# A change to a kernel

A Trainium2 kernel in Tile. Each change is traced through the code before it is run; then its result is given, and at the end why.

## The inputs

From the reference program:

~~~python
D_MODEL = 1024
BATCH = 1
SEQ = 512
DEPTH = 2
CHUNK = 64
Q_BLOCK = 128
PLE_DIM = 256
RMS_EPS = 1e-6
SB_HEADS = 8
SB_HEAD_DIM = 64
SB_WIDTH = SB_HEADS * SB_HEAD_DIM
DA_HEADS = 4
DA_HEAD_DIM = 64
DA_V_DIM = 2 * DA_HEAD_DIM
DA_QK_WIDTH = DA_HEADS * 2 * DA_HEAD_DIM
DA_WIDTH = DA_HEADS * DA_V_DIM
ROPE_THETA = 500000.0
ROPE_DIM = DA_HEAD_DIM // 4
N_GROUPS = 4
EXPERTS_PER_GROUP = 8
N_EXPERTS = N_GROUPS * EXPERTS_PER_GROUP
TOP_K = 2
EXPERT_HIDDEN = 256
MOE_BLOCK = 256
IN_SIZES = (SB_WIDTH, SB_WIDTH, SB_WIDTH, DA_QK_WIDTH, DA_QK_WIDTH, DA_WIDTH, D_MODEL, D_MODEL)
IN_WIDTH = sum(IN_SIZES)
IN_OFFSETS = tuple(int(o) for o in np.cumsum(IN_SIZES)[:-1])
DEPTH_2 = 1
HEAD_DIM = 64
SCALE = HEAD_DIM ** -0.5
NEG_INF = -1e30
EPS = 1e-6
A_GROUPS = ((128, 1), (512, 4), (2048, 16))
A_HEADS_PER_GROUP = 4
A_HEADS = A_HEADS_PER_GROUP * len(A_GROUPS)
A_WIDTH = A_HEADS * HEAD_DIM
A_OUT = A_HEADS_PER_GROUP * HEAD_DIM
LRU_WIDTH = D_MODEL // 2
LRU_C = 8.0
def setup_inputs(seed=0):
    out = dict(first_inputs(seed))
    for name, value in second_inputs(seed + 1).items():
        if name != "x":
            out[name + "_2"] = value
    return out
def setup_inputs(seed=0):
    import zlib
    import numpy as np
    out = dict(_drawn_inputs(seed))
    spreads = {}
    factors = {'b_router_group': 3.354,
     'g_ple': 14.838,
     'lru_ba_2': 42.466,
     'lru_bx_2': 8.0,
     'b_router_expert': 2.726}
    for name, (base, spread) in spreads.items():
        noise = np.random.default_rng([zlib.crc32(name.encode()), seed]).standard_normal(out[name].shape)
        drawn = base * np.exp(spread * noise) if base else spread * noise
        out[name] = jnp.asarray(drawn.astype(out[name].dtype))
    for name, factor in factors.items():
        out[name] = (out[name] * factor).astype(out[name].dtype)
    return out
~~~

## The kernel

This version passes the check below. Parts that the changes do not touch are left out, as marked.

~~~python
import math
from contextlib import ExitStack
import numpy as np
import concourse.bass as bass
import concourse.tile as tile
from concourse import mybir
from concourse.bass import ds
F32 = mybir.dt.float32
F32R = mybir.dt.float32r
BF16 = mybir.dt.bfloat16
I32 = mybir.dt.int32
AF = mybir.ActivationFunctionType
OP = mybir.AluOpType
AX = mybir.AxisListType
PSUM = bass.MemoryType.PSUM
S, D = 512, 1024
EPS = 1e-6
NEG = -1e30
MAGIC = 12582912.0
EARLY = dict(then=0, rope=-30, cut=20, norm=0, trans=0, route=0, fold=0, y=0, gather=0, hs=0, dma=0)
RAW, WHL, NWU = 4, 6, 5
HT = 4
LM, LH, LF = 1, 1, 3
GAT = (-25, -24, -23, -22, -9, -15, -13, -11, -9)
BAT = (-7, -5)
CAT = (40, 2)
ROPE_FREQ = (1.0, 0.1939227432012558, 0.03760603070259094, 0.007292664609849453, 0.0014142135623842478,
             0.00027424818836152554, 5.3182957344688475e-05, 1.0313385246263351e-05)
ROPE_SWAP = [(i + 8) % 16 if i < 16 else i for i in range(32)]
CONST = {}
def _const_array():
    cols = []
    pos = 0
    def put(name, a):
        nonlocal pos
        a = np.asarray(a, np.float32)
        cols.append(a)
        CONST[name] = (pos, a.shape[1])
        pos += a.shape[1]
# ... lines 40 to 46 left out
    put("iota", np.tile(np.arange(256), (128, 1)))
    put("slot", i[:, None] + 128 * np.arange(18)[None, :])
    put("down4", np.tile([4, 3, 2, 1], (128, 1)))
    put("down8", np.tile(np.arange(8, 0, -1), (128, 1)))
    put("d64", np.tile(1984 - 64 * np.arange(32), (128, 1)))
    put("e64", np.tile(64 * np.arange(32), (128, 1)))
# ... lines 53 to 63 left out
def _bucket(d):
    if d < 16:
        return max(d, 0)
    big = np.log(np.float32(d) / np.float32(16)) / np.float32(math.log(2048 / 16)) * np.float32(16)
    return min(16 + int(big), 31)
REL = {}
def _rel_array():
    cols = []
    pos = 0
    for name, n, top, ok, mul in (("c", 639, 511, lambda d: d >= 0, 1), ("a0", 383, 255, lambda d: 0 <= d <= 128, 1),
                                  ("a1", 255, 127, lambda d: d >= 0, 4),
                                  ("a2", 255, 127, lambda d: d >= 0 and d % 4 == 0, 4)):
        a = np.zeros((33, n), np.float32)
        for j in range(n):
            d = top - j
            a[_bucket(d * mul) if ok(d) else 32, j] = 1.0
        cols.append(a)
        REL[name] = (pos, n)
        pos += n
    return np.ascontiguousarray(np.concatenate(cols, 1))
CONST_ARRAY = _const_array()
REL_ARRAY = _rel_array()
class Kern:
    def __init__(self, ctx, tc, A, out, dbg=None, stop=None):
        self.tc, self.nc, self.A, self.out = tc, tc.nc, A, out
        self.dbg, self.stop = dbg or {}, stop
        self.n = 0
        self.const = ctx.enter_context(tc.tile_pool(name="const", bufs=1))
        self.sb = ctx.enter_context(tc.tile_pool(name="sb", bufs=1))
        self.ps = ctx.enter_context(tc.tile_pool(name="ps", bufs=1, space=PSUM))
        self.dr = ctx.enter_context(tc.tile_pool(name="dr", bufs=1, space=bass.MemoryType.DRAM))
        self.ph = None
        ctx.callback(lambda: self.ph.close())
        self.phase("mix")
    PHASES = {"mix": dict(tmp=7, g=4, f16=2, reset=1), "moe": dict(y=1, gs=2, g=4, X=2, hid=2, wu=NWU)}
    def phase(self, name):
        if self.ph is not None:
            self.ph.close()
        self.ph = ExitStack()
        self.n += 1
        self.phsb = self.ph.enter_context(self.tc.tile_pool(name=f"{name}{self.n}", bufs=1, reuse_waits="tile"))
        self.phbufs = dict(self.PHASES[name])
    def ring(self, tag, shape, dt):
        return self.t(tag, shape, dt, bufs={"raw": RAW, "wh": WHL}[tag])
    def t(self, tag, shape, dt=F32, bufs=None):
        self.n += 1
        if tag in self.phbufs:
            return self.phsb.tile(shape, dt, tag=tag, name=f"{tag}_{self.n}", bufs=self.phbufs[tag])
        return self.sb.tile(shape, dt, tag=tag, name=f"{tag}_{self.n}", bufs=bufs)
    BUFS = {"q": 12, "o": 8}
    def F4(self, shape, dt=F32, tag="tmp"):
        return self.t(tag, shape, dt, bufs=self.BUFS.get(tag))
    def small(self, shape, dt=F32):
        return self.t("small", shape, dt, bufs=16)
    def pst(self, tag, shape, bufs):
        self.n += 1
        return self.ps.tile(shape, F32, tag=tag, name=f"{tag}_{self.n}", bufs=bufs)
    def mmps(self, shape):
        return self.pst("mm", shape, 2)
    def cst(self, shape, dt=F32, name=None):
        self.n += 1
        return self.const.tile(shape, dt, name=f"c_{name or ''}{self.n}")
    def consts(self):
        nc = self.nc
        keep = CONST["keep"][1]
        c = self.cst([128, keep], name="all")
        nc.sync.dma_start(c, self.A["const"][:, 0:keep])
        self.c = {k: c[:, a:a + w] for k, (a, w) in CONST.items() if a < keep}
        self.ident = self.c["ident"]
# ... lines 133 to 145 left out
        self.before = self.cst([128, 128], BF16, name="before")
        nc.vector.tensor_copy(self.before, c["before"])
        self.onesb = self.cst([128, 128], BF16, name="onesb")
        nc.vector.tensor_scalar(self.onesb, c["nones"], -1.0, None, op0=OP.mult)
    def rope_tables(self):
# ... lines 151 to 157 left out
        self.trig = self.dr.tile([128, 2, S], F32, name="trig")
        cs = self.F4([128, 2, S])
# ... lines 160 to 178 left out
    def copyH(self, o, i, eng, scale=1.0):
        nc = self.nc
        if eng == "act":
            nc.scalar.activation(o, i, AF.Copy, scale=scale)
        elif isinstance(scale, float) and scale == 1.0:
            nc.vector.tensor_copy(o, i)
        else:
            nc.vector.tensor_scalar(o, i, scale, None, op0=OP.mult)
    def subL(self, o, i, h, eng, scale=1.0):
        nc = self.nc
        h = h.bitcast(F32)
        e = nc.gpsimd if eng == "pool" else nc.vector
        if not (isinstance(scale, float) and scale == 1.0):
            self.nc.vector.scalar_tensor_tensor(o, i, scale, h, op0=OP.mult, op1=OP.subtract)
        else:
            e.tensor_sub(o, i, h)
    def wload(self, src, a, b, eH="act", eL="dve"):
        raw = self.ring("raw", [128, a, b], F32)
        for d, ap in src:
            self.nc.sync.dma_start(raw if d is None else raw[:, :, d], ap)
        return self.wcut(raw, a, b, eH, eL)
    def early(self, what):
        return self.tc.high_priority(EARLY[what])
    def wcut(self, raw, a, b, eH="act", eL="dve"):
        h, l = (self.ring("wh", [128, a, b], F32R) for _ in range(2))
        with self.early("cut"):
            self.copyH(h, raw, eH)
            self.subL(l, raw, h, eL)
        return h, l
    def wk(self, w, c0, kh):
        return [(None, w[:, c0:c0 + 256].rearrange("(p k) c -> p k c", k=8)[:, kh * 4:kh * 4 + 4])]
    def wn(self, w, c0, kh):
        return [(None, w[kh * 512:kh * 512 + 512, c0:c0 + 256].rearrange("(k p) c -> p k c", p=128))]
    def mm3(self, ps, aH, aL, bH, bL, first, last):
        mm = self.nc.tensor.matmul
        mm(ps, aH, bH, start=first, stop=False, skip_group_check=True)
        mm(ps, aH, bL, start=False, stop=False, skip_group_check=True)
        mm(ps, aL, bH, start=False, stop=last, skip_group_check=True)
    def load_x(self, src, between=()):
        xs = []
        for tt in range(4):
            x = self.F4([128, D], tag="q")
            self.nc.sync.dma_start(x, src[tt * 128:(tt + 1) * 128, :])
            xs.append(x)
            if tt < len(between):
                between[tt]()
        return xs
    def bcast(self, src, n):
        return bass.AP(tensor=src.tensor, offset=src.offset, ap=[[0, 128], [1, n]])
    def gbcast(self, g):
        t = self.F4([128, D])
        self.nc.sync.dma_start(t, self.bcast(g, D))
        return t
# ... lines 232 to 238 left out
        for _ in range(3):
# ... lines 240 to 246 left out
    def squares(self, x, c, out):
        self.nc.scalar.activation(self.t("reset", [128, 256]), x[:, c * 256:c * 256 + 256], AF.Square,
                                  accum_out=out)
    def norm(self, x, gb, perm=True, tag="tmp", out=None, ss=None):
        nc = self.nc
        h = self.F4([128, 8, 128], tag=tag)
# ... lines 253 to 264 left out
    def scale_rows(self, h, x, r, gb):
        self.nc.vector.scalar_tensor_tensor(h.rearrange("t k p -> t p k"), x.rearrange("t (p k) -> t p k", k=8), r,
                                            gb.rearrange("t (p k) -> t p k", k=8), op0=OP.mult, op1=OP.mult)
    def stats(self, xs):
        ss = self.t("ss", [128, 4, 4], bufs=1)
        return ss, lambda c, tt: self.squares(xs[tt], c, ss[:, tt, c:c + 1])
# ... lines 271 to 274 left out
        ps = [self.F4([128, D], tag="q") for _ in range(4)]
        hs = []
        def then(c, tt):
            cs = slice(c * 256, c * 256 + 256)
            nc.gpsimd.tensor_mul(ps[tt][:, cs], xs[tt][:, cs], b1[:, cs])
            self.squares(xs[tt], c, ss[:, tt, 0, c:c + 1])
            self.squares(ps[tt], c, ss[:, tt, 1, c:c + 1])
            if c == 3:
                s = self.small([128, 2])
                nc.vector.reduce_sum(s, ss[:, tt], axis=AX.X)
                nc.vector.scalar_tensor_tensor(s[:, 1:2], s[:, 0:1], EPS, s[:, 1:2], op0=OP.mult, op1=OP.add)
                h = self.F4([128, 8, 128])
                self.scale_rows(h, ps[tt], self.rstd(s[:, 1:2], D, eps=EPS * EPS), b2)
                hs.append(h)
                nc.scalar.activation(xs[tt], ps[tt], AF.Copy, scale=self.rstd(s[:, 0:1], D))
                nc.sync.dma_start(dst[tt * 128:tt * 128 + 128, :], xs[tt])
        return then, hs
    def transpose_h(self, h, tt, hT):
        nc = self.nc
        ps = self.pst("z", [128, 8, 128], 2)
        sl = slice(tt * 128, (tt + 1) * 128)
        with self.early("trans"):
            for i in range(8):
                nc.tensor.transpose(ps[:, i, :], h[:, i, :], self.ident)
            for half, o in enumerate(hT):
                p = ps[:, half * 4:half * 4 + 4]
                nc.scalar.activation(o[:, 0, :, sl], p, AF.Copy)
                nc.vector.tensor_sub(o[:, 1, :, sl], p, o[:, 0, :, sl].bitcast(F32))
    def new_hT(self):
        return [self.t("f16", [128, 2, 4, S], F32R) for _ in range(2)]
# ... lines 305 to 310 left out
        for tt in range(4):
# ... lines 312 to 318 left out
    def hk(self, hT, k, hl, sl=slice(None)):
        return hT[k // 4][:, hl, k % 4, sl]
    def proj_f(self, hT, w, c0, eL="dve"):
        ps = [self.mmps([128, S]) for _ in range(2)]
        for kh in range(2):
            wc = self.wload(self.wk(w, c0, kh), 4, 256, eL=eL)
            for mt in range(2):
                sl = slice(mt * 128, (mt + 1) * 128)
                for k in range(4):
                    self.mm3(ps[mt], wc[0][:, k, sl], wc[1][:, k, sl], hT[kh][:, 0, k], hT[kh][:, 1, k],
                             kh == 0 and k == 0, kh == 1 and k == 3)
        return ps
    def split_ps(self, o, ps, scale=1.0, eL="dve"):
        self.copyH(o[:, 0], ps, "act", scale)
        self.subL(o[:, 1], ps, o[:, 0], eL, scale)
    def tanh_half(self, o, i):
        self.last_tanh = self.nc.scalar.activation(o, i, AF.Tanh, scale=0.5)
    def after(self, ins, first):
        self.tc.add_manual_dep(ins.ins, first.ins.name, mybir.DependencyInfo(
            mybir.DependencyClass.NoSync, mybir.DependencyReason.DATA), reason="activation tables")
    def log_table(self, behind):
        self.pre = self.nc.scalar.preload_act_table_set("natural_log_exp_and_others")
        self.after(self.pre, behind)
    def dump(self, name, ap):
        if name in self.dbg:
            self.nc.sync.dma_start(self.dbg[name], ap)
    def dump_f(self, name, tiles):
        if name in self.dbg:
            for i, o in enumerate(tiles):
                t = self.F4([128, S])
                self.nc.vector.tensor_add(t, o[:, 0].bitcast(F32), o[:, 1].bitcast(F32))
                self.nc.sync.dma_start(self.dbg[name][i * 128:(i + 1) * 128], t)
    def proj_qk(self, hT, w, cols, scale, rope=False):
        nc = self.nc
        r = []
        for ps in self.proj_f(hT, w, cols):
# ... lines 355 to 369 left out
        for tp in range(2):
# ... lines 371 to 395 left out
    def all_of(self, f, *a):
        r = []
        for _ in f(*a, r):
            pass
        return r
    def sb_mask(self, e, n):
        e = e[:, :, n - 128:n]
        self.nc.gpsimd.affine_select(out=e, in_=e, pattern=[[0, 2], [-1, 128]],
                                     compare_op=OP.is_gt, fill=0.0, base=0, channel_multiplier=1)
    def weigh(self, po, v, vc, w):
        nk = w[0].shape[1]
        for x, y in ((0, 0), (1, 0), (0, 1)):
            for kt in range(nk):
                self.nc.tensor.matmul(po, v[kt // 2][:, x, kt % 2, vc], w[y][:, kt, :], start=x + y + kt == 0,
                                      stop=y == 1 and kt == nk - 1, skip_group_check=True)
# ... lines 411 to 496 left out
        for tt in range(4):
# ... lines 498 to 501 left out
        for tt in range(4):
# ... lines 503 to 521 left out
    def add_out(self, xs, lhs, w, cfn, then=None):
        nc = self.nc
        for c in range(4):
            wc = [self.wload(cfn(w, c * 256, kh), 4, 256) for kh in range(2)]
            for tt in range(4):
# ... lines 527 to 533 left out
                if then is not None:
                    then(c, tt)
    def mix(self, l, x_src, xs, gb=None, ss=None):
        A, nc = self.A, self.nc
        w = A["w_in"][l]
# ... lines 539 to 548 left out
        self.reset = self.t("reset", [128, 2 * S])
# ... lines 550 to 561 left out
        gates = []
        def gate(c):
            g = [self.F4([128, 2, S], tag="g") for _ in range(2)]
            for i in range(2):
                for mt, ps in enumerate(self.proj_f(hT, w, 3072 + i * 1024 + c * 256)):
                    self.tanh_half(g[mt][:, i], ps)
            return g
# ... lines 569 to 636 left out
        def logits(c, sl, o):
            for j in range(2):
                self.mm3(lt[:, sl], wrs[:, 0, 2 * c + j], wrs[:, 1, 2 * c + j], o[:, 0, j], o[:, 1, j],
                         c == 0 and j == 0, c == 3 and j == 1)
        def then(c, tt):
            nonlocal todo
            now = [f for n, f in todo if n == 1]
            todo = [(n - 1, f) for n, f in todo if n > 1]
            for f in now:
                f()
            todo.append((1, lambda: turn(c, tt)))
            if c == 3 and tt == 3:
                todo.sort(key=lambda x: -x[0])
                todo.pop()[1]()
            if c == 3:
                h = self.norm(xs[tt], gb, out=r[:, tt:tt + 1])
                while tt == 3 and todo:
                    todo.sort(key=lambda x: -x[0])
                    todo.pop()[1]()
                o = [self.F4([128, 8, 128], F32R, "o") for _ in range(2)]
                self.copyH(o[0], h, "act")
                self.subL(o[1], h, o[0], "pool")
                hs.append(o)
        return then
    def moe_route(self, l, xs):
# ... lines 662 to 664 left out
        R = self.F4([128, 1024], tag="g")
        R2 = self.F4([128, 1024], tag="g")
        off = [0, 0]
        def cut(n, which=0):
            t = (R, R2)[which][:, off[which]:off[which] + n]
            off[which] += n
            assert off[which] <= 1024
            return t
# ... lines 673 to 677 left out
        ps = self.mmps([128, 4, 36])
        for tt in range(4):
# ... lines 680 to 688 left out
        c32 = lambda: cut(32).rearrange("p (t e) -> p t e", t=4)
        def first_max(x, mx, n, wt, tmp, oh):
            v.tensor_tensor(tmp, x, b4(mx, n), op=OP.is_equal)
            v.tensor_mul(tmp, tmp, wt[:, None, :].to_broadcast([128, 4, n]))
            m2 = c4()
            v.reduce_max(m2, tmp, axis=AX.X)
            v.tensor_tensor(oh, tmp, b4(m2, n), op=OP.is_equal)
# ... lines 696 to 708 left out
        E = cut(256, 1).rearrange("p (i t g e) -> p i t g e", i=2, t=4, g=4)
# ... lines 710 to 715 left out
        mm = nc.tensor.matmul
        mm(cp[:, 0], self.before, Eb, start=True, stop=False, skip_group_check=True)
        for tt in range(3):
            mm(cp[:, 0, tt + 1:], self.onesb, Eb[:, tt:tt + 1, :].to_broadcast([128, 3 - tt, 32]), start=False,
               stop=tt == 2, skip_group_check=True)
        for tt in range(4):
# ... lines 722 to 728 left out
        it = self.t("ovt", [1, 32], I32, bufs=1)
        v.tensor_scalar(it[:, 16:17], oe[0:1, 31:32], -1.0, 0.0, op0=OP.add, op1=OP.max)
        v.tensor_sub(dl, oe, nb)
        v.scalar_tensor_tensor(dl, dl, 64.0, self.c["d64"], op0=OP.mult, op1=OP.add)
        V, W = (cut(128, 1).rearrange("p (t e) -> p t e", t=4) for _ in range(2))
# ... lines 734 to 737 left out
        G = self.t("gates", [128, 4, 4], bufs=1)
# ... lines 739 to 757 left out
        GHL = self.t("ghl", [128, 4, 2, 3], F32R, bufs=1)
# ... lines 759 to 767 left out
    def moe(self, l, xs):
        A, nc = self.A, self.nc
        v = nc.vector
        mm = lambda *a, **k: nc.tensor.matmul(*a, **k, skip_group_check=True)
        wg, wu, wd = A["w_exp_gate"][l], A["w_exp_up"][l], A["w_exp_down"][l]
        pk = lambda w: w.rearrange("(p k) c -> p k c", k=8)
        NG = 17
        ne = lambda g: 1 if g == NG - 1 else 2
        IN, OUT = {}, {}
        for g, tags in ((0, ("raw", "raw", "wh", "wh")), (1, ("q",) * 4)):
            for c in range(4):
                for i in range(2):
                    t = self.t(tags[c], [128, 2, 2, 256], F32, bufs={"raw": RAW, "wh": WHL, "q": 12}[tags[c]])
                    for j, w in enumerate((wg, wu)):
                        nc.sync.dma_start(t[:, j], pk(w[2 * g + i])[:, 2 * c:2 * c + 2])
                    for k in range(2):
                        IN[g, i, 2 * c + k] = t[:, :, k]
        hs, G, GHL, oe, it = self.moe_route(l, xs)
        steps, up, dn = [], {}, {}
        for g in range(NG + 1):
            if g < NG:
                up[g] = len(steps)
                steps += [("up", g, j) for j in range(4 * ne(g))]
            if g > 0:
                if g == NG:
                    steps += [None] * 2
                dn[g - 1] = len(steps)
                steps += [("dn", g - 1, j) for j in range(2 * ne(g - 1))]
        N = len(steps)
        extra = []
        def weights(g, i):
            if g < NG - 1:
                return wg[2 * g + i], wu[2 * g + i], wd[2 * g + i]
            if not extra:
                e = nc.values_load(it[0:1, 0:1], engines=[mybir.EngineType.SP], min_val=0, max_val=31,
                                   skip_runtime_bounds_check_because="one of the 32 experts")
                extra.extend(w[ds(e, 1)].rearrange("o a b -> (o a) b") for w in (wg, wu, wd))
            return extra
        way_in = [(g, h, i) for g in range(2, NG) for h in range(2) for i in range(ne(g))]
        way_out = [(g, k, i) for g in range(NG) for k in range(2) for i in range(ne(g))]
        out_tags = ("wh",) * 2 + ("raw",) * 4 + ("wh",) * 4
        loads, nout = {}, [0]
        def load_in():
            if way_in:
                g, h, i = way_in.pop(0)
                t = self.t("wu", [128, 2, 4, 256])
                for j, w in enumerate(weights(g, i)[:2]):
                    nc.sync.dma_start(t[:, j], pk(w)[:, 4 * h:4 * h + 4])
                for k in range(4):
                    IN[g, i, 4 * h + k] = t[:, :, k]
                free = up[g] + (4 * h + 3 if ne(g) == 2 else 2 * h + 1)
                loads.setdefault(free, []).append(load_in)
        def load_out():
            if way_out:
                g, k, i = way_out.pop(0)
                tag = out_tags[nout[0] % 10]
                nout[0] += 1
                t = OUT[g, i, k] = self.t(tag, [128, 1024], F32, bufs={"raw": RAW, "wh": WHL}[tag])
                nc.sync.dma_start(t, weights(g, i)[2][k * 128:k * 128 + 128])
                loads.setdefault(dn[g] + (2 * k + 1 if ne(g) == 2 else 1), []).append(load_out)
        self.phase("moe")
        OHs, GSs, Xs, SG, Y, OHT, HID, PS = {}, {}, {}, {}, {}, {}, {}, {}
        todo = {}
        def at(s, *fs):
            todo.setdefault(max(s, 0), []).extend(fs)
        def gather_oh(u, tt):
            if tt == 0:
                pr = G[:, :, 2:4]
                if u > 0:
                    pr = self.small([128, 4, 2])
                    nc.vector.tensor_scalar(pr, G[:, :, 2:4], -256.0 * u, None, op0=OP.add)
                OHs[u] = self.F4([128, 4, 256], F32R, "g"), pr
            OH, pr = OHs[u]
            io = self.c["iota"]
            v.tensor_scalar(OH[:, tt], io, pr[:, tt, 0:1], None, op0=OP.is_equal)
            v.scalar_tensor_tensor(OH[:, tt], io, pr[:, tt, 1:2], OH[:, tt].bitcast(F32), op0=OP.is_equal, op1=OP.add)
        def gather_gates(u):
            OH = OHs[u][0]
            pg = self.pst("tp", [128, 2, 2, 3], 1)
            for p in range(2):
                for tt in range(4):
                    mm(pg[:, p], OH[:, tt, p * 128:p * 128 + 128], GHL[:, tt], start=p == 0 and tt == 0, stop=tt == 3)
            def gates():
                gs = self.small([128, 2, 4])
                v.tensor_copy(gs[:, :, 0:3], pg[:, :, 1])
                v.tensor_add(gs[:, :, 0:3], gs[:, :, 0:3], pg[:, :, 0])
                for p in range(2):
                    v.scalar_tensor_tensor(gs[:, p, 3:4], gs[:, p, 2:3], self.c["slot"][:, 2 * u + p:2 * u + p + 1],
                                           gs[:, p, 0:1], op0=OP.is_equal, op1=OP.mult)
                v.tensor_add(gs[:, :, 3], gs[:, :, 3], gs[:, :, 1])
                GSs[u] = gs[:, :, 3]
            return gates
        def gather_rows(u, kk):
            OH = OHs[u][0]
            if kk == 0:
                Xs[u] = self.t("X", [128, 8, 256])
            n = 128 * min(2, NG - 2 * u)
            pz = self.pst("z", [128, 2, 256], 2)
            for k in range(2):
                for hl in range(2):
                    for tt in range(4):
                        mm(pz[:, k, 0:n], hs[tt][hl][:, kk * 2 + k], OH[:, tt, 0:n],
                           start=k == 0 and hl == 0 and tt == 0, stop=hl == 1 and tt == 3)
            return lambda: self.copyH(Xs[u][:, kk * 2:kk * 2 + 2, 0:n], pz[:, :, 0:n], "act" if kk % 2 == 0 else "dve")
        def back(u, p):
            n = 64 * ne(2 * u + p)
            if p == 0:
                oh = self.F4([128, 2, 512], F32R, "g")
                OHT[2 * u], OHT[2 * u + 1] = oh[:, 0], oh[:, 1]
            tp = self.pst("tp", [128, 4, 128], 1)
            for tt in range(4):
                nc.tensor.transpose(tp[0:n, tt], OHs[u][0][:, tt, p * 128:p * 128 + n].bitcast(F32), self.ident)
            return lambda: nc.scalar.copy(OHT[2 * u + p][0:n], tp[0:n].rearrange("p t s -> p (t s)"))
        def gate(g, part):
            u, p = divmod(g, 2)
            r = slice(0, 64 * ne(g))
            if part == 0:
                SG[g] = self.t("gs", [128, 256])
                self.tanh_half(SG[g][r], PS["a", g][r, 0])
            else:
                sg, pa = SG[g], PS["a", g]
                v.scalar_tensor_tensor(sg[r], sg[r], 1.0, pa[r, 0], op0=OP.add, op1=OP.mult)
                v.scalar_tensor_tensor(sg[r], sg[r], GSs[u][r, p:p + 1], pa[r, 1], op0=OP.mult, op1=OP.mult)
        def hidden(g):
            n = 64 * ne(g)
            th = self.pst("tp", [128, 2, n], 1)
            for k in range(2):
                nc.tensor.transpose(th[:, k], SG[g][0:n, k * 128:k * 128 + 128], self.ident[0:n, 0:n])
            hid = HID[g] = self.t("hid", [128, 2, n])
            return lambda: nc.scalar.copy(hid, th)
        def rows(g, x):
            n = 64 * ne(g)
            py = PS["y", g][0:n]
            if x == 0:
                Y[g] = self.F4([128, 1024], F32R, "q"), self.F4([128, 1024], F32R, "q")
                self.copyH(Y[g][0][0:n], py, "act")
            else:
                self.subL(Y[g][1][0:n], py, Y[g][0][0:n], "dve")
        def combine(gs, tt, h):
            po = self.pst("o", [128, 512], 1)
            cs = slice(h * 512, h * 512 + 512)
            for g in gs:
                n = 64 * ne(g)
                for x in range(2):
                    mm(po, OHT[g][0:n, tt * 128:tt * 128 + 128], Y[g][x][0:n, cs], start=g == gs[0] and x == 0,
                       stop=g == gs[-1] and x == 1)
            return lambda: v.tensor_add(xs[tt][:, cs], xs[tt][:, cs], po)
        def fold(ps):
            o = self.t("y", [64, ps.shape[1]])
            nc.scalar.copy(o, ps[64:128])
            return o, lambda: v.tensor_add(o, o, ps[0:64])
        def folded(key, g, ps, then):
            o, add = fold(ps)
            def rest():
                add()
                PS[key, g] = o if key == "y" else o.rearrange("p (j c) -> p j c", j=2)
                then()
            return rest
        def work(s):
            kind, g, j = steps[s]
            two = ne(g) == 2
            if kind == "up":
                if j == 0:
                    PS["a", g] = self.mmps([128, 2, 256])
                pa, X = PS["a", g], Xs[g // 2]
                for i in range(2):
                    k, e = (j, i) if two else (2 * j + i, 0)
                    x0 = (g % 2 * 2 + e) * 64
                    mm(pa[64 * i:64 * i + 64], X[:, k, x0:x0 + 64], IN.pop((g, e, k)), start=j == 0, stop=j == 4 * ne(g) - 1)
                if j == 4 * ne(g) - 1:
                    if two:
                        at(s + 1, lambda: gate(g, 0))
                        at(s + 2, lambda: gate(g, 1))
                    else:
                        at(s + 1, lambda: folded("a", g, pa.rearrange("p j c -> p (j c)"),
                                                 lambda: (gate(g, 0), gate(g, 1))))
                    at(max(s + 4, dn[g] - HT), lambda: hidden(g))
            else:
                if j == 0:
                    PS["y", g] = self.pst("z", [128, 1024], 2)
                py = PS["y", g]
                for i in range(2):
                    k, q, e = (j // 2, j % 2, i) if two else (i, j, 0)
                    cs = slice(q * 512, q * 512 + 512)
                    mm(py[64 * i:64 * i + 64, cs], HID[g][:, k, 64 * e:64 * e + 64], OUT[g, e, k][:, cs],
                       start=k == 0 or not two, stop=k == 1 or not two)
                if j == 2 * ne(g) - 1:
                    if two:
                        at(s + 1, lambda: rows(g, 0))
                        at(s + 2, lambda: rows(g, 1))
                    else:
                        at(s + 1, lambda: folded("y", g, py, lambda: (rows(g, 0), rows(g, 1))))
            for f in loads.pop(s, ()):
                f()
        for u in range(1, 9):
            for tt in range(4):
                at(24 * u + GAT[tt], lambda u=u, tt=tt: gather_oh(u, tt))
            at(24 * u + GAT[4], lambda u=u: gather_gates(u))
            for kk in range(4):
                at(24 * u + GAT[5 + kk], lambda u=u, kk=kk: gather_rows(u, kk))
        for u in range(9):
            for p in range(2 if u < 8 else 1):
                at(max(24 * u + BAT[p], 2 + p), lambda u=u, p=p: back(u, p))
        for j in range(7):
            for x in range(8):
                at(min(CAT[0] + 24 * j + CAT[1] * x, N + x - 8), lambda j=j, x=x: combine((2 * j, 2 * j + 1), x // 2, x % 2))
        self.moe_overflow(l, xs, hs, G, it, oe)
        for n in range(10):
            if n < 2:
                load_out()
            if n < NWU:
                load_in()
        for tt in range(4):
            gather_oh(0, tt)
        for kk in range(4):
            gather_rows(0, kk)()
        gather_gates(0)()
        self.moe_blocks(oe, it)
        ET = mybir.EngineType
        with self.tc.manual_schedule(engines={ET.PE, ET.Activation, ET.DVE, ET.Pool}):
            for s in range(N + 8):
                for f in todo.pop(s, ()):
                    f = f()
                    if callable(f):
                        at(s + 1, f)
                if s in (3, 7) and s < N:
                    for _ in range(4):
                        loads.setdefault(s, []).append(load_out)
                if s < N and steps[s]:
                    work(s)
            assert not todo and not way_in and not way_out
        for t0 in (0, 2):
            po = [self.pst("z", [128, 2, 512], 2) for _ in range(2)]
            for g in range(14, NG):
                for tt in (t0, t0 + 1):
                    for h in range(2):
                        for x in range(2):
                            mm(po[tt - t0][:, h], OHT[g][0:64 * ne(g), tt * 128:tt * 128 + 128],
                               Y[g][x][0:64 * ne(g), h * 512:h * 512 + 512], start=g == 14 and x == 0, stop=g == NG - 1 and x == 1)
            for tt in (t0, t0 + 1):
                v.tensor_add(xs[tt], xs[tt], po[tt - t0].rearrange("p h c -> p (h c)"))
        self.phase("mix")
    def moe_blocks(self, oe, it):
        v = self.nc.vector
        ft = self.t("y", [1, 16, 32])
        v.tensor_tensor(ft, oe[0:1, None, :].to_broadcast([1, 16, 32]),
                        self.c["iota"][0:1, 0:16, None].to_broadcast([1, 16, 32]), op=OP.is_le)
        fe = self.small([1, 16])
        v.reduce_sum(fe, ft, axis=AX.X)
        v.tensor_scalar(it[:, 0:16], fe, 31.0, None, op0=OP.min)
    def moe_overflow(self, l, xs, hs, G, it, oe):
        A, nc = self.A, self.nc
        v = nc.vector
        mm = lambda *a, **k: nc.tensor.matmul(*a, **k, skip_group_check=True)
        ws = [A[n][l] for n in ("w_exp_gate", "w_exp_up", "w_exp_down")]
        base = self.t("ovb", [128, 1], bufs=1)
        v.memset(base, 2112.0)
        n = nc.values_load(it[0:1, 16:17], min_val=0, max_val=15,
                           skip_runtime_bounds_check_because="1024 rows make at most 16 blocks past the first")
        with self.tc.For_i(0, n) as i:
            self.moe_blocks(oe, it)
            e = nc.values_load(it[0:1, ds(i + 1, 1)], engines=[mybir.EngineType.SP], min_val=0, max_val=31,
                               skip_runtime_bounds_check_because="a block belongs to one of the 32 experts")
            wg, wu, wd = [w[ds(e, 1)].rearrange("o a b -> (o a) b") for w in ws]
            pr = self.small([128, 4, 2])
            v.tensor_scalar(pr, G[:, :, 2:4], base, None, op0=OP.subtract)
            OH = self.F4([128, 4, 64], F32R, "g")
# ... lines 1035 to 1039 left out
            for tt in range(4):
                mm(pg, OH[:, tt].bitcast(F32), G[:, tt, 0:4], start=tt == 0, stop=tt == 3)
            gs = self.small([64, 4])
            v.tensor_scalar(gs[:, 0:1], pg[:, 2:3], base[0:64], None, op0=OP.subtract)
            v.tensor_tensor(gs[:, 0:1], gs[:, 0:1], self.c["slot"][0:64, 0:1], op=OP.is_equal)
            v.tensor_mul(gs[:, 1:2], pg[:, 0:1], gs[:, 0:1])
            v.tensor_scalar(gs[:, 0:1], gs[:, 0:1], 0.0, None, op0=OP.is_equal)
            v.tensor_mul(gs[:, 2:3], pg[:, 1:2], gs[:, 0:1])
            v.tensor_add(gs[:, 1:2], gs[:, 1:2], gs[:, 2:3])
            v.tensor_scalar(gs[:, 1:2], gs[:, 1:2], 0.5, None, op0=OP.mult)
            X = self.t("X", [128, 8, 64])
            pz = self.pst("z", [128, 8, 64], 2)
            for k in range(8):
                for hl in range(2):
                    for tt in range(4):
                        mm(pz[:, k], hs[tt][hl][:, k], OH[:, tt], start=k + hl + tt == 0, stop=hl == 1 and tt == 3)
            nc.scalar.copy(X, pz)
            pa = self.mmps([128, 2, 256])
# ... lines 1058 to 1107 left out
        for tt in range(4):
# ... lines 1109 to 1116 left out
        for tt in range(4):
# ... lines 1118 to 1146 left out
    def rel_tables(self):
# ... lines 1148 to 1156 left out
        for name, h0, nh in (("c", 12, 8), ("a0", 0, 4), ("a1", 4, 4), ("a2", 8, 4)):
# ... lines 1158 to 1167 left out
            d = self.dr.tile([nh, n + 1], F32, name=f"rel_{name}")
            nc.sync.dma_start(d[:, 0:n], b[:, 0:n])
            self.rel[name] = (d, n + 1)
    def rel_tile(self, name, h0, n, tag):
        d, pitch = self.rel[name]
        ap = d[:]
        w = self.ring("raw", [128, 2, n], F32) if tag == "raw" else self.F4([128, 2, n], tag=tag)
        self.nc.sync.dma_start(w, bass.AP(tensor=ap.tensor, offset=ap.offset + h0 * pitch,
                                          ap=[[1, 128], [pitch, 2], [1, n]]))
        return w
# ... lines 1178 to 1337 left out
    def lru(self, hT, w, between, after):
# ... lines 1339 to 1344 left out
        tp = self.pst("tp", [128, 32], 1)
        nc.tensor.transpose(tp, pr, self.ident[0:32, 0:32])
        P = self.t("lrup", [128, 8, 4], bufs=1)
# ... lines 1348 to 1444 left out
    def hybrid(self, x_src, hs=None):
# ... lines 1446 to 1465 left out
        gates = {}
        def gate(c, i):
            g = gates[c, i] = self.F4([128, 2, S], tag="g")
            for mt, ps in enumerate(self.proj_f(hT, w, 4864 + i * 1024 + c * 256, "pool")):
                self.tanh_half(g[:, mt], ps)
        oA = []
        def between(i):
            if i == 0:
                self.dilated_weights(lse)
            else:
                oA.extend(self.dilated_sum(lse, ogs))
# ... lines 1477 to 1505 left out
    def ffn(self, xs, ss, then):
# ... lines 1507 to 1511 left out
        hid = []
# ... lines 1513 to 1522 left out
        rows = lambda c, k0, kc: [(None, wd[k0 * 128:(k0 + kc) * 128, c * 256:c * 256 + 256].rearrange("(k p) c -> p k c", p=128))]
        def add(c, tt, acc):
            cs = slice(c * 256, c * 256 + 256)
            nc.vector.tensor_add(xs[tt][:, cs], xs[tt][:, cs], acc)
            then(c, tt)
# ... lines 1528 to 1548 left out
        for tt in range(4):
            sl = slice(tt * 128, tt * 128 + 128)
            acc = self.mmps([128, 256])
            for k in range(22):
                w = ws[k // 4]
                self.mm3(acc, hid[k][:, 0, sl], hid[k][:, 1, sl], w[0][:, k % 4], w[1][:, k % 4], k == 0, k == 21)
            add(3, tt, acc)
    def last_norm(self, xs, g, dst):
# ... lines 1557 to 1559 left out
        ps = [self.F4([128, D], tag=tag) for tag in ("o", "o", "g", "g")]
        def then(c, tt):
            cs = slice(c * 256, c * 256 + 256)
            self.squares(xs[tt], c, ss[:, tt, c:c + 1])
            (nc.gpsimd if c < 3 else nc.vector).tensor_mul(ps[tt][:, cs], xs[tt][:, cs], gb[:, cs])
            if c == 3:
                s = self.small([128, 1])
                nc.vector.reduce_sum(s, ss[:, tt], axis=AX.X)
                r = self.rstd(s, D)
                nc.scalar.activation(ps[tt][:, 0:512], ps[tt][:, 0:512], AF.Copy, scale=r)
                nc.vector.tensor_scalar(ps[tt][:, 512:1024], ps[tt][:, 512:1024], r, None, op0=OP.mult)
                nc.sync.dma_start(dst[tt * 128:tt * 128 + 128, :], ps[tt])
        return then
def build(tc, A, out, dbg=None, stop=None):
    with ExitStack() as ctx:
        K = Kern(ctx, tc, A, out, dbg, stop)
        def dump(name, xs):
            for tt in range(4):
                K.dump(f"{name}_{tt}", xs[tt])
        def spill(name, xs):
            d = K.dr.tile([S, D], F32, name=name)
            for tt in range(4):
                K.nc.sync.dma_start(d[tt * 128:tt * 128 + 128, :], xs[tt])
            return d
        gb = []
        first = K.load_x(A["x"][0], (lambda: gb.append(K.gbcast(A["g_mix"][0])), K.consts))
        src, xs, ss = A["x"][0], first, None
        for l in range(2):
            xs = K.mix(l, src, xs, gb.pop() if gb else None, ss)
            dump("x1", xs)
            K.moe(l, xs)
            dump("x2", xs)
            if l == 0:
                then = None
            else:
                src = K.dr.tile([S, D], F32, name="x_2")
# ... lines 1596 to 1600 left out
                K.log_table(K.last_tanh)
        xs, ss = K.hybrid(src, hs)
        dump("y1", xs)
        K.ffn(xs, ss, K.last_norm(xs, A["g_final_2"], out))
_INS = ['x', 'p', 'positions', 'g_mix', 'w_in', 'lam_q1', 'lam_k1', 'lam_q2', 'lam_k2', 'g_subln', 'w_br_a',
        'w_br_b', 'w_o', 'g_ffn', 'w_router_group', 'b_router_group', 'w_router_expert', 'b_router_expert',
        'w_exp_gate', 'w_exp_up', 'w_exp_down', 'g_ple', 'w_ple', 'w_ple_gate', 'g_final', 'rel_bias_2',
        'g_mix_2', 'w_in_2', 'conv_w_2', 'conv_b_2', 'lru_wa_2', 'lru_ba_2', 'lru_wx_2', 'lru_bx_2',
        'lru_lam_2', 'p_a_2', 'p_b_2', 'p_c_2', 'w_out_2', 'g_ffn_2', 'w_gu_2', 'w_down_2', 'g_final_2']
def kernel(**inputs):
    import concourse.bacc as _bacc
    from concourse.bass_utils import run_bass_kernel_spmd as _run
    nc = _bacc.Bacc("TRN2", target_bir_lowering=False, num_devices=1)
    arrays = {f"in_{n}_dram": np.ascontiguousarray(inputs[n]) for n in _INS}
    arrays["const_dram"] = CONST_ARRAY
    arrays["rel_dram"] = REL_ARRAY
    aps = {n: nc.dram_tensor(n, a.shape, mybir.dt.from_np(a.dtype), kind="ExternalInput").ap()
           for n, a in arrays.items()}
    A = {n: aps[f"in_{n}_dram"] for n in _INS}
    A["const"], A["rel"] = aps["const_dram"], aps["rel_dram"]
    out = nc.dram_tensor("out_0_dram", (1, S, D), F32, kind="ExternalOutput").ap()
    with tile.TileContext(nc) as tc:
        build(tc, A, out[0])
    r = _run(nc, [arrays], core_ids=[0])
    return r.results[0]["out_0_dram"]
~~~

## The check

Each version is built for the chip and then run in the instruction-level simulator with its race detector on. The run must end, and the outputs must be finite and agree with the reference within bounds. A version can fail by a data race, a semaphore race, a deadlock, NaN or inf, wrong values, a read of memory that it has not written, or a refusal by the build. The simulator fills memory that was never written with NaN and refuses most reads of bytes that still belong to an earlier tile. Tile gives a tile its slot at its first write; tiles of one tag take their slots in the order in which the code first writes them, while other ready work may be reordered; a deadlock over slots is found when the kernel is built. The race detector takes semaphore waits and drains, with what follows from them, as order. Queue order serves between TensorE's matmuls and transposes, except in the row-tile case below; on another engine it does not order a compute instruction's write after an earlier compute instruction's read, whatever the distance. It also counts as data races, when nothing orders them, two engines on one PSUM bank and 32-partition quadrant, reads included; two matmuls from different row tiles of one tiling mode into one bank and quadrant; and two Pool instructions in which different Q7 cores both read or both write the same 16 partitions, the cores being counted from each operand's start partition. A wait on an engine's compute instruction covers its earlier compute instructions. Most reads of SBUF or PSUM bytes last written under another tensor's name are refused, padding included.

## Change 1, to the kernel above

~~~diff
--- before.py
+++ after.py
@@ -18,12 +18,8 @@
 NEG = -1e30
 MAGIC = 12582912.0
 EARLY = dict(then=0, rope=-30, cut=20, norm=0, trans=0, route=0, fold=0, y=0, gather=0, hs=0, dma=0)
-RAW, WHL, NWU = 4, 6, 5
-HT = 4
+RAW, WHL, NWU = 4, 6, 6
 LM, LH, LF = 1, 1, 3
-GAT = (-25, -24, -23, -22, -9, -15, -13, -11, -9)
-BAT = (-7, -5)
-CAT = (40, 2)
 ROPE_FREQ = (1.0, 0.1939227432012558, 0.03760603070259094, 0.007292664609849453, 0.0014142135623842478,
              0.00027424818836152554, 5.3182957344688475e-05, 1.0313385246263351e-05)
 ROPE_SWAP = [(i + 8) % 16 if i < 16 else i for i in range(32)]
@@ -95,7 +91,7 @@
         self.ph = None
         ctx.callback(lambda: self.ph.close())
         self.phase("mix")
-    PHASES = {"mix": dict(tmp=7, g=4, f16=2, reset=1), "moe": dict(y=1, gs=2, g=4, X=2, hid=2, wu=NWU)}
+    PHASES = {"mix": dict(tmp=7, g=4, f16=2, reset=1), "moe": dict(y=1, gs=2, g=5, X=2, hid=2, wu=NWU)}
     def phase(self, name):
         if self.ph is not None:
             self.ph.close()
@@ -787,12 +783,12 @@
         for g in range(NG + 1):
             if g < NG:
                 up[g] = len(steps)
-                steps += [("up", g, j) for j in range(4 * ne(g))]
+                steps.append(("up", g))
             if g > 0:
                 if g == NG:
-                    steps += [None] * 2
+                    steps.append(None)
                 dn[g - 1] = len(steps)
-                steps += [("dn", g - 1, j) for j in range(2 * ne(g - 1))]
+                steps.append(("dn", g - 1))
         N = len(steps)
         extra = []
         def weights(g, i):
@@ -815,8 +811,7 @@
                     nc.sync.dma_start(t[:, j], pk(w)[:, 4 * h:4 * h + 4])
                 for k in range(4):
                     IN[g, i, 4 * h + k] = t[:, :, k]
-                free = up[g] + (4 * h + 3 if ne(g) == 2 else 2 * h + 1)
-                loads.setdefault(free, []).append(load_in)
+                loads.setdefault((up[g], 4 * h + 3), []).append(load_in)
         def load_out():
             if way_out:
                 g, k, i = way_out.pop(0)
@@ -824,7 +819,7 @@
                 nout[0] += 1
                 t = OUT[g, i, k] = self.t(tag, [128, 1024], F32, bufs={"raw": RAW, "wh": WHL}[tag])
                 nc.sync.dma_start(t, weights(g, i)[2][k * 128:k * 128 + 128])
-                loads.setdefault(dn[g] + (2 * k + 1 if ne(g) == 2 else 1), []).append(load_out)
+                loads.setdefault((dn[g], 2 * k + 1), []).append(load_out)
         self.phase("moe")
         OHs, GSs, Xs, SG, Y, OHT, HID, PS = {}, {}, {}, {}, {}, {}, {}, {}
         todo = {}
@@ -924,53 +919,54 @@
                 then()
             return rest
         def work(s):
-            kind, g, j = steps[s]
+            kind, g = steps[s]
             two = ne(g) == 2
             if kind == "up":
-                if j == 0:
-                    PS["a", g] = self.mmps([128, 2, 256])
-                pa, X = PS["a", g], Xs[g // 2]
-                for i in range(2):
-                    k, e = (j, i) if two else (2 * j + i, 0)
-                    x0 = (g % 2 * 2 + e) * 64
-                    mm(pa[64 * i:64 * i + 64], X[:, k, x0:x0 + 64], IN.pop((g, e, k)), start=j == 0, stop=j == 4 * ne(g) - 1)
-                if j == 4 * ne(g) - 1:
-                    if two:
-                        at(s + 1, lambda: gate(g, 0))
-                        at(s + 2, lambda: gate(g, 1))
-                    else:
-                        at(s + 1, lambda: folded("a", g, pa.rearrange("p j c -> p (j c)"),
-                                                 lambda: (gate(g, 0), gate(g, 1))))
-                    at(max(s + 4, dn[g] - HT), lambda: hidden(g))
+                pa, X = self.mmps([128, 2, 256]), Xs[g // 2]
+                PS["a", g] = pa
+                n = 4 * ne(g)
+                for j in range(n):
+                    for i in range(2):
+                        k, e = (j, i) if two else (2 * j + i, 0)
+                        x0 = (g % 2 * 2 + e) * 64
+                        mm(pa[64 * i:64 * i + 64], X[:, k, x0:x0 + 64], IN.pop((g, e, k)), start=j == 0, stop=j == n - 1)
+                    for f in loads.pop((s, k), ()):
+                        f()
+                if two:
+                    gate(g, 0)
+                    gate(g, 1)
+                else:
+                    at(s + 1, lambda: folded("a", g, pa.rearrange("p j c -> p (j c)"), lambda: (gate(g, 0), gate(g, 1))))
+                at(max(s + 2, dn[g] - 1) + (not two), lambda: hidden(g))
             else:
-                if j == 0:
-                    PS["y", g] = self.pst("z", [128, 1024], 2)
-                py = PS["y", g]
-                for i in range(2):
-                    k, q, e = (j // 2, j % 2, i) if two else (i, j, 0)
-                    cs = slice(q * 512, q * 512 + 512)
-                    mm(py[64 * i:64 * i + 64, cs], HID[g][:, k, 64 * e:64 * e + 64], OUT[g, e, k][:, cs],
-                       start=k == 0 or not two, stop=k == 1 or not two)
-                if j == 2 * ne(g) - 1:
-                    if two:
-                        at(s + 1, lambda: rows(g, 0))
-                        at(s + 2, lambda: rows(g, 1))
-                    else:
-                        at(s + 1, lambda: folded("y", g, py, lambda: (rows(g, 0), rows(g, 1))))
-            for f in loads.pop(s, ()):
-                f()
+                py = PS["y", g] = self.pst("z", [128, 1024], 2)
+                n = 2 * ne(g)
+                for j in range(n):
+                    for i in range(2):
+                        k, q, e = (j // 2, j % 2, i) if two else (i, j, 0)
+                        cs = slice(q * 512, q * 512 + 512)
+                        mm(py[64 * i:64 * i + 64, cs], HID[g][:, k, 64 * e:64 * e + 64], OUT[g, e, k][:, cs],
+                           start=k == 0 or not two, stop=k == 1 or not two)
+                    for f in loads.pop((s, j), ()):
+                        f()
+                if two:
+                    rows(g, 0)
+                    rows(g, 1)
+                else:
+                    at(s + 1, lambda: folded("y", g, py, lambda: (rows(g, 0), rows(g, 1))))
         for u in range(1, 9):
             for tt in range(4):
-                at(24 * u + GAT[tt], lambda u=u, tt=tt: gather_oh(u, tt))
-            at(24 * u + GAT[4], lambda u=u: gather_gates(u))
-            for kk in range(4):
-                at(24 * u + GAT[5 + kk], lambda u=u, kk=kk: gather_rows(u, kk))
-        for u in range(9):
-            for p in range(2 if u < 8 else 1):
-                at(max(24 * u + BAT[p], 2 + p), lambda u=u, p=p: back(u, p))
-        for j in range(7):
-            for x in range(8):
-                at(min(CAT[0] + 24 * j + CAT[1] * x, N + x - 8), lambda j=j, x=x: combine((2 * j, 2 * j + 1), x // 2, x % 2))
+                at(4 * u - 6 + tt // 2, lambda u=u, tt=tt: gather_oh(u, tt))
+            at(max(4 * u - 3, 1), lambda u=u: gather_gates(u))
+        for x in range(4):
+            for u in range(9):
+                if u:
+                    at(max(4 * u - 4 + x, 1), lambda u=u, x=x: gather_rows(u, x))
+                if x < 2 and 2 * u + x < NG:
+                    at(max(4 * u - 2 + x, 1 + x), lambda u=u, x=x: back(u, x))
+            for j in range(7):
+                for y in range(2):
+                    at(min(4 * j + 6 + x, N), lambda j=j, x=x, y=y: combine((2 * j, 2 * j + 1), x, y))
         self.moe_overflow(l, xs, hs, G, it, oe)
         for n in range(10):
             if n < 2:
@@ -983,16 +979,15 @@
             gather_rows(0, kk)()
         gather_gates(0)()
         self.moe_blocks(oe, it)
+        for k in (3, 7):
+            loads.setdefault((0, k), []).extend([load_out] * 4)
         ET = mybir.EngineType
         with self.tc.manual_schedule(engines={ET.PE, ET.Activation, ET.DVE, ET.Pool}):
             for s in range(N + 8):
                 for f in todo.pop(s, ()):
                     f = f()
                     if callable(f):
-                        at(s + 1, f)
-                if s in (3, 7) and s < N:
-                    for _ in range(4):
-                        loads.setdefault(s, []).append(load_out)
+                        f()
                 if s < N and steps[s]:
                     work(s)
             assert not todo and not way_in and not way_out
@@ -1610,7 +1605,7 @@
 def kernel(**inputs):
     import concourse.bacc as _bacc
     from concourse.bass_utils import run_bass_kernel_spmd as _run
-    nc = _bacc.Bacc("TRN2", target_bir_lowering=False, num_devices=1)
+    nc = _bacc.Bacc("TRN2", target_bir_lowering=False, num_devices=1, dynamic_dma_scratch_size=1024)
     arrays = {f"in_{n}_dram": np.ascontiguousarray(inputs[n]) for n in _INS}
     arrays["const_dram"] = CONST_ARRAY
     arrays["rel_dram"] = REL_ARRAY
~~~

### Trace

1. Hunks in order.
   - Constants: `NWU` goes 5→6; `HT`, `GAT`, `BAT`, `CAT` are removed.
   - `PHASES["moe"]`: `g` goes 4→5 and `wu` follows `NWU`.
   - `steps`: one entry per group instead of one per matmul pair, with one `None` instead of two.
   - `load_in`, `load_out`: `loads` keys become pairs (step, k) or (step, j).
   - `work`: whole groups. `gate` and `rows` are called at once for two-expert groups, and `hidden` at a new step. PSUM tags mm, z, tp; SBUF tags gs, q, hid.
   - `at` table: new steps for `gather_oh`, `gather_gates`, `gather_rows`, `back`, `combine`.
   - Driver: returned callables run at once, and the eight `load_out` calls are preset at keys (0,3) and (0,7).
   - `Bacc(..., dynamic_dma_scratch_size=1024)`.

2. Step numbers. The loop gives up0=0, up1=1, dn0=2, up2=3, dn1=4. So up g=2g-1 for g≥1 and dn g=2g+2 for g≤15. up16=31, dn15=32, `None` at 33, dn16=34, N=35. The driver runs to s=42, and the last registered item is the y fold of group 16 at 35, so `assert not todo` holds on that side.

3. Are the `loads` keys all reached? In an up group `loads.pop((s, k), ())` follows the inner loop. With two experts k=j=0..7. In group 16 k=2j+1=1,3,5,7. Keys `4 * h + 3` are 3 and 7, so both are met. In a dn group keys are 1 and 3 with j=0..3, both met; group 16 has j=0,1, so (34,3) is never popped. Does that lose a load? `way_out` has 16·4+2=66 entries. Two go before the loop, eight at step 0, and 56 more by the frees of groups 0..13, so the list is empty after dn13. `way_in` has 14·4+2=58: six first, the last two at up14, k=7. Both asserts hold.

4. Slots of raw and wh. Group 0 inputs hold four raw (k=0..3) and four wh (k=4..7). The first two `load_out` take wh slots 5 and 6 of 6. At (0,3) four raw loads follow the k=3 matmuls; at (0,7) four wh loads follow k=7. The tags by `nout` are wh×2, raw×4, wh×4, which agrees. Later, (dn0,1) frees nout 0,1 (wh) and issues 10,11 (wh); (dn0,3) frees 2,3 (raw) and issues 12,13 (raw). dn g needs nout 4g..4g+3 and ten are issued ahead, so every tile exists before it is read.

5. wu with six slots. First: (2,0,0),(2,0,1),(2,1,0),(2,1,1),(3,0,0),(3,0,1). At up2, k=3 the loads (3,1,0),(3,1,1) are issued into what the preceding matmuls freed; at k=7 (4,0,·). up3 needs all of group 3, issued by then. Each load in the loop waits for its slot on matmuls written before it, so a cycle between SP and PE over these slots does not arise.

6. Is g=5 enough? OH0 is written before the loop, OH1 at 0, OHT0 at 1, OH2 and OHT1 at 2. At step 6 come OH3 and OHT2. OH0's last read is `back(0,1)` at 2, OH1's is at 3. Live at 6: OH2, OH3, OHT0 (read by combine 0 at 6..9), OHT1, OHT2, which is five. At step 10: OH3, OH4, OHT1, OHT2, OHT3, five again, OHT0 having ended at 9. At 30: OH8, OHT6, OHT7, OHT8. The count never reaches six, so the write of OH3 ahead of combine 0 does not wait on a later instruction.

7. Are q slots enough with earlier `rows`? Group 1 inputs use eight of twelve, with xs the other four; they end at step 1. Y0, Y1, Y2, Y3 come at 2, 4, 6, 8. Y4 is at work(10), while combine 0 finishes in step 9. Y12 comes at 26, combine 4 having ended at 25; Y14 at 30 with combine 5 ended at 29. Y16 is written at 35, after combine 6 ended at 33. It holds.

8. X, gs, hid. `gather_rows(u,x)` runs at 4u-4+x, for u=1 at 1,1,2,3. up(2u)=4u-1 runs after the todo list of its step, which contains part x=3. Xs[u] is first written at 4u-4 (u≥2), and Xs[u-2] was last read at up(2u-3)=4u-7. For u=8 n=128 columns are written and up16 reads 0:64. SG g is written at 2g-1; `hidden(g)` is at 2g+1, before work(2g+1) writes SG(g+1). Group 0: max(2,1)=2, ahead of dn0. Group 16: fold at 32, hidden at max(33,33)+1=34, ahead of dn16 in work(34). Two slots suffice for each.

9. Who writes OH, its scalars and GSs before use? `gather_oh(1,tt)` gets steps -2,-2,-1,-1, all clipped to 0 in tt order, so `OHs[1]` exists at tt=0. `gather_gates(1)` is at 1. For general u: OH at 4u-6 and 4u-5, rows from 4u-4, gates at 4u-3, `gate(2u)` at 4u-1. Each precedes its reader. `back(u,0)` at 4u-2 allocates `oh` before `back(u,1)` at 4u-1; u=8 has part 0 only, by `2 * u + x < NG`. `combine` j starts at 4j+6, with Y(2j+1) at 4j+4 and OHT(2j+1) at 4j-1 (at 2 for j=0).

10. PSUM. tp and o have one buffer. With callables run at once, each writer is followed in program order by its reader before the next tile of the tag. mm and z: `gate` and `rows` follow their matmuls directly; group 16's pa is read at 32, py at 35. Tags total 2+4+1+1=8 banks. Start flags are the old ones, in the same order within a group, and no second accumulation group opens in the same bank and quadrants in between. The Trainium skill says a first matmul clears the bits of its whole bank and written quadrants. The two halves of pa and py lie in different quadrants, so neither clears the other. Does an ACT read of py meet the DVE read of the same banks? `subL` needs `Y[g][0]` from that ACT copy, which orders them.

11. Removed waits. The old one-step delay between a PE group and its reader was spacing, not a semaphore; Tile derives the waits from tile accesses. All four engines follow one sequential program; with each tile's readers written before the next tile that takes its slot (steps 4 to 10), in-order queues cannot wait in a ring. `f = f()` then `f()`: `folded` returns `rest`, whose `then` runs at once; `gather_oh` returns None. Lambdas bind u, x, y, j by default arguments, and g is local to each `work` call.

12. Space. moe phase: y 4, gs 2, g 20, X 16, hid 2, wu 48 = 92 KiB; it was 4+2+16+16+2+40=80. mix: tmp 28 + g 16 + f16 32 + reset 4 = 80. The peak grows by 12 KiB, i.e. 12288 bytes. The Trainium skill's SBUF page gives 16 KiB per partition as the descriptor carveout for SWDGE; at 1024 bytes 15360 come free, so growth is covered by 3072 if the unit is bytes per partition. Is the small ring used? Every printed `dma_start` is on `nc.sync`, which the skill says has no SBUF descriptor ring; the indexed expert loads are on SP too. Omitted lines may differ and are not guessed at.

13. y tag with one slot: `moe_blocks` writes it before the loop, the a fold uses it at 32, and its last readers (`gate` on group 16) end in that step; the y fold takes it at 35. The removed names `HT`, `GAT`, `BAT`, `CAT` have no printed use left.

14. Weighing. No fault was followed to a failure. The tightest places are the g ring, full at five at step 6, closed by `at(min(4 * j + 6 + x, N), ...)` ending OHT0 at 9 before OHT3 at 10, and the space, closed by the scratch argument. What stays open is whether the builder takes 1024 and whether an omitted Pool DMA needs more. The forecast is a pass, with a refusal by the build the likeliest alternative.

Verdict before the run: it passes the check (chance of passing: 83 in 100).

### Result

The version passed the check.

## Why change 1 passed

A near version deadlocked:

~~~text
DeadlockException: Deadlock detected!
Tile o_1149_6951 (needed by I-6952, InstDMACopy from kernel.py::1101) is waiting for a slot of tag 'o' of pool 'sb' (bufs=8); all of that tag's slots are held by o_612_3924, o_613_3925, o_620_3971, o_621_3972, o_627_4019, o_628_4020, o_634_4087, o_635_4088.
Tile tp_740_4649 (needed by I-4650, InstMatmult from kernel.py::874) is waiting for a slot of tag 'tp' of pool 'ps' (bufs=1); all of that tag's slots are held by tp_738_4639.
[cut]
~~~

From that version to this one:

~~~diff
--- before.py
+++ after.py
@@ -988,5 +988,5 @@
                     f = f()
                     if callable(f):
-                        at(s + 1, f)
+                        f()
                 if s < N and steps[s]:
                     work(s)
~~~

The risk is the single `tp` buffer, shared by `gather_gates`, `back` and `hidden`. The new table puts two of them in one step: `at(max(4 * u - 3, 1), ...)` gives `gather_gates(1)` step 1, and `max(4 * u - 2 + x, 1 + x)` gives `back(0, 0)` step 1 too. Calling `f()` at once writes the first tile's copy before the second tile is written, so program order never needs a slot whose reader comes later.

The near version's `at(s + 1, f)` put that reader in step 2. The second `tp` write then blocks PE. Step 1's `work` still writes group 1's matmuls behind it and, on DVE, `gate(1, 1)`, which needs those matmuls and stands ahead of the deferred `gates()` copy. That is a ring. The message says `tp_740` waits for `tp_738`. Counting `self.n`, 738 is likely `gather_gates(1)`'s `pg`, 739 `back`'s `oh` and 740 its `tp`. The wait on tag `o` is likely a consequence: eight held `o` tiles, probably `hs`, whose later gathers never run.

The earlier kernel also deferred readers, but for u of 1 or more its `GAT` and `BAT` put gates at 24u-9 and backs at 24u-7 and 24u-5. For u = 0 the backs stand at steps 2 and 3, and the copy of `back(0, 0)` is written after the transposes of `back(0, 1)`; that passed, since nothing ahead of that copy on ACT in the loop needs PE work behind those transposes. The deciding rule, from the code and message: within `manual_schedule`, a one-buffer tile's reader must not stand, on its engine, behind work that needs what PE does after the first write of the next tile of its tag; writing the reader before that next tile ensures this, as long as no write ahead of the reader waits for a slot of another tag on a later instruction.

On a chip. No chip run of this version is shown, and a pass in the simulator leaves that open.

The trace in hindsight. The forecast was right. Step 10 decided it: "each writer is followed in program order by its reader before the next tile of the tag"; step 11 draws the absence of a ring from it. The trace did not point to step 1, where the gates and `back` tiles first meet.



The step numbers, load counts, five `g` tiles, `q` order, eight banks and 92 against 80 KiB recount correctly. Step 12 rested on left-out lines for Pool DMAs and on a conditional unit for 1024; the pass settles that the build accepts the value and the space, and that the check meets no fault from it, not what the unit is.

To carry over. When several pieces of work in a manual schedule are merged into fewer steps, list for each one-buffer tag which pieces now share a step, and check that each tile's reader is written before the next tile's first write, or that nothing ahead of it on its engine needs work queued behind that write.
